# Hybrid block: gated delta rule plus dilated attention, projected with residual

A Trainium2 kernel in Tile, and a series of changes to it. Each change is traced through the code, then its result is given.

The kernel splits inputs and weights into high and low F32R parts and projects them with three matmuls per product, on the tensor engine, into PSUM tiles of `psA`. `conv_proj`, `stage1a` and `inverse` prepare the delta rule in chunks of 64 tokens, and `chain` carries the state through 32 chunks for each pair of heads. `att_half` runs dilated attention in two halves of 1024 queries: `sc` holds scores, `pt` the transposes of their exponentials, `pv` the weighted values, and the three patterns are merged by their minima and sums. The last part multiplies both branches by the output weights and adds the residual. The waits for data come from tracked reads and writes of the tiles, and a slot passes to the next tile of its tag once every access of the earlier tile is finished.

## The inputs

The reference program's inputs, by name, type and shape:

~~~text
x: float32 [1, 2048, 1024]
norm_w: float32 [1, 1024]
w_in: float32 [1, 1024, 4104]
conv_w: float32 [1, 4, 1536]
a_log: float32 [1, 4]
dt_bias: float32 [1, 4]
dn_norm_w: float32 [1, 128]
q_norm_w: float32 [1, 64]
k_norm_w: float32 [1, 64]
rel_bias: float32 [8, 32]
w_out: float32 [1, 1024, 1024]
~~~

## The kernel

This version passes the check below.

~~~python
import math
from contextlib import ExitStack
import numpy as np
import concourse.bass as bass
import concourse.tile as tile
from concourse import mybir
F32 = mybir.dt.float32
F32R = mybir.dt.float32r
AF = mybir.ActivationFunctionType
ALU = mybir.AluOpType
AX = mybir.AxisListType
PSUM = bass.MemoryType.PSUM
DRAM = bass.MemoryType.DRAM
P = 128
S = 2048
D = 1024
KT = 8
NT = 16
EPS = 1e-6
NEG = -1.0e30
CH = 64
PR1A = (400000, 420000)
PE1A = 300000
PRINV = (440000, 760000)
PGATE = 1900000
PRPREP = 1200000
PROUT = 1000000
PJB = 2
SC1 = 3
QB, POB, FBB, PRB = 2, 2, 2, 3
CPE = ((0, 0, 0), (1, 1, 1))
EVE = (1, 1, 1)
PATT0 = 2400000
PSPLIT = 1950000
PATTERNS = ((128, 1), (512, 4), (2048, 16))
N_BUCKETS = 32
MAX_DISTANCE = 2048
def make_consts():
    i = np.arange(P)
    same = (i[:, None] // CH) == (i[None, :] // CH)
    ident = np.eye(P)
    tri = same & (i[:, None] <= i[None, :])
    strict = same & (i[:, None] > i[None, :])
    even = np.repeat((i < CH)[:, None], P, 1)
    odd = ~even
    j = (i % CH)[:, None]
    q = np.arange(CH)[None, :]
    mneg = np.where(q >= j, 0.0, NEG)
    id64 = (q == j)
    return np.concatenate([np.asarray(a, np.float32) for a in (ident, mneg, id64, tri, strict, even, odd)], 1)
def t5_bucket(dist):
    max_exact = N_BUCKETS // 2
    d = np.maximum(dist, 1).astype(np.float64)
    large = max_exact + (np.log(d / max_exact) / math.log(MAX_DISTANCE / max_exact)
                         * (N_BUCKETS - max_exact)).astype(np.int32)
    large = np.minimum(large, N_BUCKETS - 1)
    return np.where(dist < max_exact, dist, large).astype(np.int32)
def make_onehot():
    oh = np.zeros((N_BUCKETS + 1, 3, 256), np.float32)
    step = 191 - np.arange(256)
    ok = (step >= 0) & (step <= 128)
    for p, (_, r) in enumerate(PATTERNS):
        b = t5_bucket(np.clip(step, 0, 128) * r)
        oh[b[ok], p, np.nonzero(ok)[0]] = 1.0
        oh[N_BUCKETS, p, ~ok] = NEG
    return oh.reshape(N_BUCKETS + 1, 768)
def dap(t, off, dims):
    return bass.AP(tensor=t.tensor, offset=t.offset + off, ap=[list(d) for d in dims])
def hybrid(tc, xT, x, norm_w, w_in, conv_w, a_log, dt_bias, dn_norm_w, q_norm_w, k_norm_w,
           rel_bias, w_out, consts, onehot, out):
    nc = tc.nc
    opened = []
    def pool(name, bufs=1, side="left", space=None):
        g = tc.tile_pool(name=name, bufs=bufs, side=side, space=space) if space is not None else \
            tc.tile_pool(name=name, bufs=bufs, side=side)
        p = g.__enter__()
        opened.append(g)
        return p, g
    def close(g):
        opened.remove(g)
        g.__exit__(None, None, None)
    dma = nc.sync.dma_start
    dr, _ = pool("dr", space=DRAM)
    qkvT_d = [[dr.tile([P, 32, 2, CH], F32, name=f"cv{w}{p}") for p in range(2)] for w in range(3)]
    zs_d = dr.tile([S, 512], F32, name="zs_d")
    gate_d = [dr.tile([P, S], F32, name=f"gate{p}") for p in range(4)]
    rows_d = dr.tile([4, 4, S], F32, name="rows_d")
    rstd_d = dr.tile([1, S], F32, name="rstd_d")
    A_d = [dr.tile([2, 16, P, CH], F32, name=f"A{i}") for i in range(2)]
    Es_d = [dr.tile([2, 16, P, CH], F32, name=f"Es{i}") for i in range(2)]
    D0_d = [dr.tile([64, 32, 32], F32, name=f"D0{i}") for i in range(2)]
    qkT_d = [[dr.tile([P, S], F32, name=f"qk{w}{p}") for p in range(4)] for w in range(2)]
    v_d = dr.tile([S, 512], F32, name="v_d")
    y_d = dr.tile([S, 512], F32, name="y_d")
    bs_d = dr.tile([8, 3, 64 * 256], F32, name="bs_d")
    ml_d = [[dr.tile([2, 96, CH], F32, name=f"ml{h}{p}") for p in range(4)] for h in range(2)]
    F_d = [[dr.tile([3, 2, 1024], F32, name=f"F{h}{p}") for p in range(4)] for h in range(2)]
    mx_d = dr.tile([4, P, S], F32, name="mx_d")
    acc_d = dr.tile([S, D], F32, name="acc_d")
    cst, _ = pool("cst")
    cs = cst.tile([P, P + 2 * CH], F32, name="cs")
    ident, mneg, id64 = cs[:, :P], cs[:, P:P + CH], cs[:, P + CH:P + 2 * CH]
    nw = cst.tile([P, KT], F32, name="nw")
    cw = cst.tile([P, 12, 4], F32, name="cw")
    rstd = cst.tile([P, NT], F32, name="rstd")
    mhalf = cst.tile([P, 4], F32, name="mhalf")
    nc.vector.memset(mhalf, -0.5)
    phalf = cst.tile([P, 4], F32, name="phalf")
    nc.vector.memset(phalf, 0.5)
    ba = cst.tile([P, 8, NT], F32, name="ba")
    egl = [cst.tile([P, 64], F32, name=f"egl{i}") for i in range(2)]
    gc_u = cst.tile([P, 64], F32, name="gc_u")
    negc_u = cst.tile([P, 64], F32, name="negc_u")
    etl_u = cst.tile([P, 64], F32, name="etl_u")
    beta_u = cst.tile([P, 64], F32, name="beta_u")
    qw = cst.tile([P, 2], F32, name="qw")
    rs2 = cst.tile([P, NT], F32, name="rs2")
    ssqk = cst.tile([P, 64], F32, name="ssqk")
    sA_u = cst.tile([P, 64], F32, name="sA_u")
    ssqq = cst.tile([P, 64], F32, name="ssqq")
    ssqo = cst.tile([P, 64], F32, name="ssqo")
    xp0, xp0_g = pool("xp0", side="right")
    xp1, xp1_g = pool("xp1", side="left")
    xh, xl = {}, {}
    def alloc_x(tb, p_):
        xh[tb] = p_.tile([P, KT, 512], F32R, name=f"xh{tb % 2}")
        xl[tb] = p_.tile([P, KT, 512], F32R, name=f"xl{tb % 2}")
    for tb in range(4):
        alloc_x(tb, xp0 if tb < 2 else xp1)
    wp, wp_g = pool("wp", side="right")
    psA, psA_g = pool("psA", side="right", space=PSUM)
    def load_w(c0, n, eng, alt=None):
        ws = []
        for hf in range(2):
            raw = wp.tile([P, 4, 260], F32, name="wraw", bufs=2)
            dma(raw[:, :, :n], dap(w_in, hf * 512 * 4104 + c0, [[4104, P], [128 * 4104, 4], [1, n]]))
            if alt is not None and hf:
                wh = alt.tile([P, 4, 260], F32R, name="whz")
                wl = alt.tile([P, 4, 260], F32R, name="wlz")
            else:
                wh = wp.tile([P, 4, 260], F32R, name="wh", bufs=3)
                wl = wp.tile([P, 4, 260], F32R, name="wl", bufs=3)
            nc.scalar.activation(wh[:, :, :n], raw[:, :, :n], AF.Copy)
            eng.tensor_tensor(wl[:, :, :n], raw[:, :, :n], wh[:, :, :n].bitcast(F32), op=ALU.subtract)
            ws += [(wh, wl, k) for k in range(4)]
        return ws
    def proj_tok(ps, ws, tt, n):
        tb, o = divmod(tt, 4)
        for kt in range(KT):
            wh, wl, k = ws[kt]
            sh = xh[tb][:, kt, o * P:(o + 1) * P]
            sl = xl[tb][:, kt, o * P:(o + 1) * P]
            nc.tensor.matmul(ps[:, :n], sh, wh[:, k, :n], start=kt == 0, stop=False)
            nc.tensor.matmul(ps[:, :n], sh, wl[:, k, :n], start=False, stop=False)
            nc.tensor.matmul(ps[:, :n], sl, wh[:, k, :n], start=False, stop=kt == KT - 1)
    def proj_ch(ps, ws, c, tb):
        for kt in range(KT):
            wh, wl, k = ws[kt]
            nc.tensor.matmul(ps, wh[:, k, c * P:(c + 1) * P], xh[tb][:, kt, :], start=kt == 0, stop=False)
            nc.tensor.matmul(ps, wh[:, k, c * P:(c + 1) * P], xl[tb][:, kt, :], start=False, stop=False)
            nc.tensor.matmul(ps, wl[:, k, c * P:(c + 1) * P], xh[tb][:, kt, :], start=False, stop=kt == KT - 1)
    sp0, sp0_g = pool("sp0")
    dma(nw, norm_w)
    dnw_b = sp0.tile([P, P], F32, name="dnw_b")
    wz = [load_w(1536, 260, nc.vector), load_w(1796, 260, nc.vector, sp0)]
    nw_b = nw[:, :, None].to_broadcast([P, KT, P])
    def split_x(tt, p_, bufs):
        tb, o = divmod(tt, 4)
        xr = p_.tile([P, 1024], F32, name="big", bufs=bufs).rearrange("p (k c) -> p k c", k=KT)
        dma(xr, dap(xT, tt * P, [[S, P], [128 * S, KT], [1, P]]))
        nc.vector.tensor_tensor(xr, xr, nw_b, op=ALU.mult)
        hs = xh[tb][:, :, o * P:(o + 1) * P]
        nc.scalar.activation(hs, xr, AF.Copy)
        nc.vector.tensor_tensor(xl[tb][:, :, o * P:(o + 1) * P], xr, hs.bitcast(F32), op=ALU.subtract)
    for tt in range(NT):
        split_x(tt, sp0, 2)
        xn = sp0.tile([P, D], F32, name="xn", bufs=2)
        dma(xn, x[tt * P:(tt + 1) * P, :])
        ssq = sp0.tile([P, 1], F32, name="ssq", bufs=2)
        nc.scalar.activation(xn, xn, AF.Square, accum_out=ssq)
        nc.vector.tensor_scalar(ssq, ssq, 1.0 / D, EPS, op0=ALU.mult, op1=ALU.add)
        nc.gpsimd.tensor_tensor(rstd[:, tt:tt + 1], ssq, mhalf[:, :1], op=ALU.pow)
        zt = sp0.tile([P, 512], F32, name="zt", bufs=2)
        for b in range(2):
            ps = psA.tile([P, 512], F32, name="pj", bufs=PJB)
            proj_tok(ps, wz[b], tt, 260)
            n = 260 if b == 0 else 252
            if tt == 0 and b == 0:
                dma(dnw_b, dap(dn_norm_w, 0, [[0, P], [1, P]]))
                dma(cw, conv_w)
                dma(cs, consts[:, :P + 2 * CH])
                for w, src in enumerate((q_norm_w, k_norm_w)):
                    for s_ in range(2):
                        dma(qw[s_ * CH:(s_ + 1) * CH, w:w + 1], dap(src, 0, [[1, CH], [1, 1]]))
                nc.vector.tensor_scalar(qw[:, 0:1], qw[:, 0:1], 0.125, None, op0=ALU.mult)
            nc.scalar.activation(zt[:, b * 260:b * 260 + n], ps[:, :n], AF.Silu, scale=rstd[:, tt:tt + 1])
            if b:
                nc.vector.tensor_scalar(ba[:, :, tt], ps[:, 252:260], rstd[:, tt:tt + 1], None, op0=ALU.mult)
        nc.gpsimd.tensor_tensor(zt.rearrange("p (h d) -> p h d", h=4), zt.rearrange("p (h d) -> p h d", h=4),
                                dnw_b[:, None, :].to_broadcast([P, 4, P]), op=ALU.mult)
        dma(zs_d[tt * P:(tt + 1) * P, :], zt)
    rb = sp0.tile([N_BUCKETS + 1, 8], F32, name="rb")
    nc.vector.memset(rb, 1.0)
    dma(rb[:N_BUCKETS, :], rel_bias)
    oh = sp0.tile([N_BUCKETS + 1, 768], F32, name="oh")
    dma(oh, onehot)
    bv = sp0.tile([8, 3, 256], F32, name="bv")
    for i in range(2):
        pb = psA.tile([P, 512], F32, name="pm", bufs=1)
        n = 512 - 256 * i
        nc.tensor.matmul(pb[:8, :n], rb, oh[:, i * 512:i * 512 + n], start=True, stop=True)
        nc.vector.tensor_copy(bv.rearrange("p a b -> p (a b)")[:, i * 512:i * 512 + n], pb[:8, :n])
    for i in range(3):
        dma(dap(bs_d, i * 64 * 256, [[3 * 64 * 256, 8], [256, 64], [1, 256]]),
            bv[:, i, None, :].to_broadcast([8, 64, 256]))
    pr = psA.tile([P, 512], F32, name="pm", bufs=1)
    nc.tensor.transpose(pr[:NT, :P], rstd, ident)
    rr = sp0.tile([NT, P], F32, name="rr")
    nc.vector.tensor_copy(rr, pr[:NT, :P])
    dma(dap(rstd_d, 0, [[P, NT], [1, P]]), rr)
    close(sp0_g)
    spc, spc_g = pool("spc")
    rstd_b = spc.tile([P, S], F32, name="rstd_b")
    dma(rstd_b, dap(rstd_d, 0, [[0, P], [1, S]]))
    sp1, sp1_g = pool("sp1")
    msk = sp1.tile([P, 4, P], F32, name="msk")
    dma(msk.rearrange("p a b -> p (a b)"), consts[:, P + 2 * CH:])
    def small(name):
        return sp1.tile([P, 64], F32, name=name)
    bt = ba[:, 0:4, :].rearrange("p h t -> p (h t)")
    at = ba[:, 4:8, :]
    be = small("be")
    nc.scalar.activation(be, bt, AF.Exp, scale=-1.0)
    nc.vector.tensor_scalar(be, be, 1.0, None, op0=ALU.add)
    nc.vector.reciprocal(be, be)
    dtb = sp1.tile([P, 4], F32, name="dtb")
    dma(dtb, dap(dt_bias, 0, [[0, P], [1, 4]]))
    ea = sp1.tile([P, 4], F32, name="ea")
    dma(ea, dap(a_log, 0, [[0, P], [1, 4]]))
    nc.scalar.activation(ea, ea, AF.Exp)
    t_, mt, e_, d_, w_, w2, pl, g_ = (small(n) for n in ("t_", "mt", "e_", "d_", "w_", "w2", "pl", "g_"))
    nc.vector.tensor_tensor(t_.rearrange("p (h t) -> p h t", h=4), at, dtb[:, :, None].to_broadcast([P, 4, NT]),
                            op=ALU.add)
    nc.vector.scalar_tensor_tensor(mt, t_, -1.0, t_, op0=ALU.mult, op1=ALU.min)
    nc.scalar.activation(e_, mt, AF.Exp)
    nc.vector.tensor_scalar(d_, e_, 2.0, None, op0=ALU.add)
    nc.vector.reciprocal(d_, d_)
    nc.vector.tensor_tensor(w_, e_, d_, op=ALU.mult)
    nc.vector.tensor_tensor(w2, w_, w_, op=ALU.mult)
    nc.vector.tensor_scalar(pl, w2, 1.0 / 17, None, op0=ALU.mult)
    for k in (15, 13, 11, 9, 7, 5, 3):
        nc.vector.scalar_tensor_tensor(pl, pl, 1.0 / k, w2, op0=ALU.add, op1=ALU.mult)
    nc.vector.scalar_tensor_tensor(pl, pl, 1.0, w_, op0=ALU.add, op1=ALU.mult)
    nc.vector.tensor_scalar(t_, t_, 0.0, None, op0=ALU.max)
    nc.vector.scalar_tensor_tensor(g_, pl, 2.0, t_, op0=ALU.mult, op1=ALU.add)
    nc.vector.scalar_tensor_tensor(g_.rearrange("p (h t) -> p h t", h=4), g_.rearrange("p (h t) -> p h t", h=4), -1.0,
                                   ea[:, :, None].to_broadcast([P, 4, NT]), op0=ALU.mult, op1=ALU.mult)
    pg = psA.tile([P, 512], F32, name="pm", bufs=1)
    for k in range(4):
        nc.tensor.matmul(pg[:, k * 64:(k + 1) * 64], msk[:, k], g_, start=True, stop=True)
    gct = sp1.tile([P, 2, 64], F32, name="gct")
    nc.vector.tensor_copy(gct, pg[:, :P].rearrange("p (k c) -> p k c", k=2))
    for k in range(2):
        nc.scalar.activation(egl[k], pg[:, (2 + k) * 64:(3 + k) * 64], AF.Exp)
    pt_ = psA.tile([P, 512], F32, name="pm", bufs=1)
    for k, src in enumerate((gct[:, 0], gct[:, 1], be)):
        nc.tensor.transpose(pt_[:64, k * P:(k + 1) * P], src, ident)
    rw = sp1.tile([64, 4, P], F32, name="rw")
    nc.vector.tensor_copy(rw[:, 0:3].rearrange("p k c -> p (k c)"), pt_[:64, :3 * P])
    nc.scalar.activation(rw[:, 3], rw[:, 0], AF.Exp)
    dma(dap(rows_d, 0, [[P, 64], [4 * S, 4], [1, P]]), rw)
    ul = sp1.tile([64, 3, P], F32, name="ul")
    for pair in range(2):
        for k in range(3):
            dma(ul[pair * 32:(pair + 1) * 32, k].rearrange("p (s i) -> p s i", s=2),
                dap(rows_d, (k * 4 + 2 * pair) * S, [[CH, 32], [S, 2], [1, CH]]))
    pu = psA.tile([P, 512], F32, name="pm", bufs=1)
    for k in range(3):
        nc.tensor.transpose(pu[:, k * 64:(k + 1) * 64], ul[:, k], ident[:64, :64])
    nc.vector.tensor_copy(gc_u, pu[:, 0:64])
    nc.scalar.activation(negc_u, pu[:, 0:64], AF.Exp)
    nc.vector.tensor_scalar(negc_u, negc_u, -1.0, None, op0=ALU.mult)
    nc.scalar.activation(etl_u, pu[:, 64:128], AF.Exp)
    nc.vector.tensor_copy(beta_u, pu[:, 128:192])
    nc.vector.scalar_tensor_tensor(rs2, rstd, 1.0 / CH, rstd, op0=ALU.mult, op1=ALU.mult)
    close(sp1_g)
    mid, mid_g = pool("mid", side="right")
    def conv_proj(w, pair):
        ws = load_w(w * 512 + pair * 256, 256, nc.gpsimd)
        for c in range(2):
            ct = w * 4 + pair * 2 + c
            prev = None
            for tb in range(4):
                ps = psA.tile([P, 512], F32, name="pj", bufs=PJB)
                proj_ch(ps, ws, c, tb)
                u = spc.tile([P, 3 + 512], F32, name="cu", bufs=2)
                if tb == 0:
                    nc.vector.memset(u[:, :3], 0.0)
                else:
                    nc.vector.tensor_copy(u[:, :3], prev[:, 512:515])
                prev = u
                nc.vector.tensor_tensor(u[:, 3:], ps, rstd_b[:, tb * 512:(tb + 1) * 512], op=ALU.mult)
                y = spc.tile([P, 512], F32, name="cy", bufs=3)
                nc.scalar.mul(y, u[:, 0:512], cw[:, ct, 0:1])
                for i in range(1, 4):
                    nc.vector.scalar_tensor_tensor(y, u[:, i:i + 512], cw[:, ct, i:i + 1], y,
                                                   op0=ALU.mult, op1=ALU.add)
                nc.scalar.activation(y, y, AF.Silu)
                dma(qkvT_d[w][pair][:, tb * 8:(tb + 1) * 8, c, :], y.rearrange("p (c i) -> p c i", i=CH))
    def gate_proj(tbs, p_, rs):
        for g2 in range(2):
            ws = load_w(3592 + g2 * 256, 256, nc.gpsimd)
            for c in range(2):
                for i, tb in enumerate(tbs):
                    ps = psA.tile([P, 512], F32, name="pj", bufs=PJB)
                    proj_ch(ps, ws, c, tb)
                    y = p_.tile([P, 512], F32, name="cy", bufs=3)
                    nc.vector.tensor_tensor(y, ps, rs[:, i * 512:(i + 1) * 512], op=ALU.mult)
                    nc.scalar.activation(y, y, AF.Silu)
                    dma(gate_d[g2 * 2 + c][:, tb * 512:(tb + 1) * 512], y)
    for pair in range(2):
        conv_proj(1, pair)
    psD, psD_g = pool("psD", space=PSUM)
    def stage1a(pair, c0):
        hf, cc = divmod(c0, 16)
        u0 = pair * 32 + c0
        kT = mid.tile([P, 4, 2, CH], F32, name="kT1", bufs=1)
        dma(kT, qkvT_d[1][pair][:, c0:c0 + 4])
        gcr = mid.tile([P, 4 * CH], F32, name="t0", bufs=2)
        for s_ in range(2):
            dma(gcr[s_ * CH:(s_ + 1) * CH, :],
                dap(rows_d, (2 * pair + s_) * S + c0 * CH, [[0, CH], [1, 256]]))
        kk = psD.tile([P, 4, CH], F32, name="A", bufs=2)
        for u in range(4):
            for s_ in range(2):
                ks = kT[:, u, s_]
                nc.tensor.matmul(kk[s_ * CH:(s_ + 1) * CH, u, :], ks, ks, start=True, stop=True)
        pr0 = tc.cur_priority
        tc.cur_priority = pr0 + PE1A
        a4 = mid.tile([P, 4 * CH], F32, name="t1", bufs=2).rearrange("p (u i) -> p u i", u=4)
        E = mid.tile([P, 4 * CH], F32, name="t2", bufs=3).rearrange("p (u i) -> p u i", u=4)
        for u in range(4):
            nc.vector.tensor_tensor_reduce(out=a4[:, u], in0=kk[:, u], in1=id64, scale=1.0, scalar=0.0,
                                           op0=ALU.mult, op1=ALU.add, accum_out=ssqk[:, u0 + u:u0 + u + 1])
            nc.vector.scalar_tensor_tensor(E[:, u], gcr[:, u * CH:(u + 1) * CH], gc_u[:, u0 + u:u0 + u + 1], mneg,
                                           op0=ALU.subtract, op1=ALU.add)
        nc.scalar.activation(E, E, AF.Exp)
        sA = sA_u[:, u0:u0 + 4]
        nc.vector.tensor_scalar(sA, ssqk[:, u0:u0 + 4], EPS, None, op0=ALU.add)
        nc.vector.reciprocal(sA, sA)
        nc.vector.tensor_tensor(sA, sA, beta_u[:, u0:u0 + 4], op=ALU.mult)
        nc.vector.tensor_tensor(E, E, sA[:, :, None].to_broadcast([P, 4, CH]), op=ALU.mult)
        nc.vector.tensor_tensor(a4, kk, E, op=ALU.mult)
        dma(A_d[hf][pair, cc:cc + 4].rearrange("u p i -> p u i"), a4)
        dma(Es_d[hf][pair, cc:cc + 4].rearrange("u p i -> p u i"), E)
        tc.cur_priority = pr0
    def inverse(hf):
        L = mid.tile([P, 1024], F32, name="big", bufs=3).rearrange("p (a b) -> p a b", a=32)
        Tt = mid.tile([P, 1024], F32, name="big", bufs=3).rearrange("p (a b) -> p a b", a=32)
        pr_ = mid.tile([P, 1024], F32, name="big", bufs=3).rearrange("p (a b) -> p a b", a=32)
        for b in range(2):
            dma(L[b * 64:(b + 1) * 64], dap(A_d[hf], b * (32 * CH + 32), [[CH * CH, 64], [CH, 32], [1, 32]]))
        nc.scalar.mul(L, L, -1.0)
        nc.vector.memset(Tt, 0.0)
        nc.vector.memset(Tt.rearrange("p c i -> p (c i)")[:, 0:1024:33], 1.0)
        for i in range(1, 32):
            nc.vector.tensor_tensor(pr_[:, :i, :i], Tt[:, :i, :i], L[:, None, :i, i].to_broadcast([P, i, i]),
                                    op=ALU.mult)
            nc.vector.tensor_reduce(Tt[:, :i, i], pr_[:, :i, :i], axis=AX.X, op=ALU.add)
        D0 = pr_
        nc.vector.tensor_copy(D0[:64], Tt[:64].rearrange("p c i -> p i c"))
        for b in range(2):
            dma(dap(A_d[hf], b * (32 * CH + 32), [[CH * CH, 64], [CH, 32], [1, 32]]), Tt[b * 64:(b + 1) * 64])
        dma(D0_d[hf].rearrange("m i c -> m (i c)"), D0[:64].rearrange("p i c -> p (i c)"))
    for hf in range(2):
        tc.cur_priority = PR1A[hf]
        for c in range(0, 16, 4):
            for p_ in range(2):
                stage1a(p_, hf * 16 + c)
        tc.cur_priority = PRINV[hf]
        inverse(hf)
    tc.cur_priority = 500000
    for w in (0, 2):
        for pair in range(2):
            conv_proj(w, pair)
    gate_proj((2, 3), spc, rstd_b[:, 1024:])
    close(spc_g)
    close(xp1_g)
    dn, dn_g = pool("dn")
    sg, sg_g = pool("sg", side="right")
    rs0 = sg.tile([P, 1024], F32, name="rs0")
    dma(rs0, dap(rstd_d, 0, [[0, P], [1, 1024]]))
    tc.cur_priority = PGATE
    gate_proj((0, 1), sg, rs0)
    close(sg_g)
    def stage2(pair, c0):
        hf, cc = divmod(c0, 16)
        u0 = pair * 32 + c0
        m0 = pair * 32 + cc * 2
        g = {}
        kT = dn.tile([P, 4, 2, CH], F32, name="kT", bufs=3)
        qT = dn.tile([P, 4, 2, CH], F32, name="qT", bufs=2)
        vT = dn.tile([P, 4, 2, CH], F32, name="vT", bufs=1)
        dma(kT, qkvT_d[1][pair][:, c0:c0 + 4])
        dma(qT, qkvT_d[0][pair][:, c0:c0 + 4])
        dma(vT, qkvT_d[2][pair][:, c0:c0 + 4])
        Qd = dn.tile([P, 4, 2, CH], F32, name="Qd", bufs=3)
        for s_ in range(2):
            dma(Qd[:, :, s_], dap(rows_d, (12 + 2 * pair + s_) * S + c0 * CH, [[0, P], [CH, 4], [1, CH]]))
        nc.gpsimd.tensor_tensor(Qd, Qd, qT, op=ALU.mult)
        E = dn.tile([P, 4, CH], F32, name="E2", bufs=2)
        dma(E, Es_d[hf][pair, cc:cc + 4].rearrange("u p i -> p u i"))
        TT = dn.tile([P, 4, CH], F32, name="TT", bufs=3)
        D0 = dn.tile([P, 4, 32], F32, name="D0t", bufs=2)
        Xs = dn.tile([P, 4, 32], F32, name="Xs", bufs=1)
        dma(TT, A_d[hf][pair, cc:cc + 4].rearrange("u p i -> p u i"))
        for s_ in range(2):
            a = s_ * CH
            dma(D0[a:a + 32], dap(D0_d[hf], (m0 + s_) * 1024, [[32, 32], [2048, 4], [1, 32]]))
        px = psD.tile([P, 2, 4, 32], F32, name="A", bufs=2)
        for u in range(4):
            for s_ in range(2):
                a, b = s_ * CH, s_ * CH + 32
                nc.tensor.matmul(px[b:b + 32, 0, u], TT[a:a + 32, u, 32:64], D0[a:a + 32, u], start=True, stop=True)
        for s_ in range(2):
            b = s_ * CH + 32
            nc.vector.tensor_copy(Xs[b:b + 32], px[b:b + 32, 0])
        for u in range(4):
            for s_ in range(2):
                a, b = s_ * CH, s_ * CH + 32
                nc.tensor.matmul(px[a:a + 32, 1, u], Xs[b:b + 32, u], TT[b:b + 32, u, 32:64], start=True, stop=True)
        for s_ in range(2):
            a = s_ * CH
            nc.scalar.mul(TT[a:a + 32, :, 32:64], px[a:a + 32, 1], -1.0)
        pq = psD.tile([P, 2, 4, CH], F32, name="A", bufs=2)
        for u in range(4):
            for s_ in range(2):
                a = s_ * CH
                kc, qc = kT[:, u, s_], qT[:, u, s_]
                nc.tensor.matmul(pq[a:a + CH, 0, u], kc, qc, start=True, stop=True)
                nc.tensor.matmul(pq[a:a + CH, 1, u], qc, qc, start=True, stop=True)
        at_ = dn.tile([P, 4, CH], F32, name="at_", bufs=3)
        nc.vector.tensor_tensor(at_, pq[:, 0], E, op=ALU.mult)
        for u in range(4):
            nc.vector.tensor_tensor_reduce(out=E[:, u], in0=pq[:, 1, u], in1=id64, scale=1.0, scalar=0.0,
                                           op0=ALU.mult, op1=ALU.add, accum_out=ssqq[:, u0 + u:u0 + u + 1])
        sk = dn.tile([P, 2, 4], F32, name="sk", bufs=2)
        nc.vector.tensor_tensor(sk[:, 0], sA_u[:, u0:u0 + 4], etl_u[:, u0:u0 + 4], op=ALU.mult)
        nc.vector.tensor_scalar(sk[:, 1], ssqk[:, u0:u0 + 4], EPS, None, op0=ALU.add)
        nc.gpsimd.tensor_tensor(sk[:, 1], sk[:, 1], phalf[:, :4], op=ALU.pow)
        Ks = dn.tile([P, 4, P], F32, name="Ks", bufs=3)
        kV = dn.tile([P, 4, P], F32, name="kV", bufs=3)
        for w, (src, dst) in enumerate(((kT, Ks), (vT, kV))):
            tp = psD.tile([P, 4, P], F32, name="A", bufs=2)
            for u in range(4):
                nc.tensor.transpose(tp[:, u], src[:, u].rearrange("p s i -> p (s i)"), ident)
            if w == 0:
                nc.vector.tensor_tensor(dst, tp, sk[:, 0, :, None].to_broadcast([P, 4, P]), op=ALU.mult)
            else:
                for u in range(4):
                    nc.scalar.mul(dst[:, u], tp[:, u], sk[:, 1, u:u + 1])
        o4 = dn.tile([P, 4, P], F32, name="o4", bufs=2)
        return dict(kT=kT, Qd=Qd, TT=TT, at=at_, Ks=Ks, kV=kV, o4=o4)
    VNb = []
    for i in range(2):
        VNb.append([dn.tile([P, 2, P], F32, name=f"VN{i}{j}") for j in range(2)])
        for t in VNb[i]:
            nc.gpsimd.memset(t, 0.0)
    Sst = []
    for pair in range(2):
        s0 = dn.tile([P, 2, P], F32, name=f"S{pair}", bufs=2)
        nc.vector.memset(s0, 0.0)
        Sst.append(s0)
    def chain(pair, c, g):
        u = c % 4
        col = pair * 32 + c
        S0 = Sst[pair]
        pcs = psD.tile([P, 4, P], F32, name="C", bufs=2)
        pc, su = pcs[:, 0:2], pcs[:, 2:4]
        po = psD.tile([P, P], F32, name="O", bufs=1)
        for s_ in range(2):
            nc.tensor.matmul(pc[s_ * CH:(s_ + 1) * CH, 0], g["kT"][:, u, s_], S0[:, s_], start=True, stop=True)
        R = dn.tile([P, P], F32, name="R", bufs=2)
        nc.vector.scalar_tensor_tensor(R, pc[:, 0], negc_u[:, col:col + 1], g["kV"][:, u], op0=ALU.mult, op1=ALU.add)
        for s_ in range(2):
            a = slice(s_ * CH, (s_ + 1) * CH)
            nc.tensor.matmul(pc[a, 1], g["TT"][a, u], R[a], start=True, stop=True)
        VN = VNb[pair][c % 2]
        nc.vector.tensor_copy(VN[:CH, 0], pc[:CH, 1])
        nc.scalar.copy(VN[CH:, 1], pc[CH:, 1])
        nc.tensor.matmul(su, g["Ks"][:, u], VN, start=True, stop=True)
        S1 = dn.tile([P, 2, P], F32, name=f"S{pair}", bufs=2)
        for s_ in range(2):
            h = 2 * pair + s_
            nc.vector.scalar_tensor_tensor(S1[:, s_], S0[:, s_], egl[c % 2][:, h * NT + c // 2:h * NT + c // 2 + 1],
                                           su[:, s_], op0=ALU.mult, op1=ALU.add)
        Sst[pair] = S1
        for s_ in range(2):
            a = slice(s_ * CH, (s_ + 1) * CH)
            nc.tensor.matmul(po[a], g["Qd"][:, u, s_], S0[:, s_], start=True, stop=False)
            nc.tensor.matmul(po[a], g["at"][a, u], VN[a, s_], start=False, stop=True)
        jk = dn.tile([P, P], F32, name="jk", bufs=1)
        nc.scalar.copy(g["o4"][:, u], po)
        nc.scalar.activation(jk, po, AF.Square, accum_out=ssqo[:, col:col + 1])
    def dn_out(pair, c0, g):
        u0 = pair * 32 + c0
        zs = dn.tile([P, 4, P], F32, name="zs", bufs=1)
        for s_ in range(2):
            h = 2 * pair + s_
            dma(zs[s_ * CH:(s_ + 1) * CH], dap(zs_d, c0 * CH * 512 + h * P, [[512, CH], [CH * 512, 4], [1, P]]))
        f = dn.tile([P, 2, 4], F32, name="f", bufs=2)
        nc.vector.tensor_scalar(f[:, 0], ssqq[:, u0:u0 + 4], EPS, EPS * P, op0=ALU.add, op1=ALU.mult)
        nc.vector.scalar_tensor_tensor(f[:, 1], ssqo[:, u0:u0 + 4], 1.0 / P, f[:, 0], op0=ALU.mult, op1=ALU.add)
        nc.gpsimd.tensor_tensor(f[:, 1], f[:, 1], mhalf[:, :4], op=ALU.pow)
        for u in range(4):
            nc.vector.scalar_tensor_tensor(g["o4"][:, u], g["o4"][:, u], f[:, 1, u:u + 1], zs[:, u],
                                           op0=ALU.mult, op1=ALU.mult)
        for s_ in range(2):
            h = 2 * pair + s_
            dma(dap(y_d, c0 * CH * 512 + h * P, [[512, CH], [CH * 512, 4], [1, P]]),
                g["o4"][s_ * CH:(s_ + 1) * CH])
    prio = {"chain": 1000000, "prep": PRPREP, "out": PROUT}
    def at_prio(k, f, *args):
        tc.cur_priority = prio[k]
        r = f(*args)
        prio[k] = tc.cur_priority
        return r
    G = {}
    for p_ in range(2):
        G[p_] = at_prio("prep", stage2, p_, 0)
    for c0 in range(0, 32, 4):
        cur = dict(G)
        for u in range(4):
            for p_ in range(2):
                at_prio("chain", chain, p_, c0 + u, cur[p_])
            if u == 0:
                for p_ in range(2):
                    if c0 + 4 < 32:
                        G[p_] = at_prio("prep", stage2, p_, c0 + 4)
        for p_ in range(2):
            at_prio("out", dn_out, p_, c0, cur[p_])
    close(psD_g)
    close(dn_g)
    late = []
    def att_post(w, g2, tt, ps):
        qn = mid.tile([P, 4 * CH], F32, name="t2", bufs=3)
        nc.scalar.copy(qn, ps)
        qn = qn.rearrange("p (h d) -> p h d", h=4)
        sq = mid.tile([P, 4 * CH], F32, name="t0", bufs=2).rearrange("p (h d) -> p h d", h=4)
        nc.gpsimd.tensor_tensor(sq, qn, qn, op=ALU.mult)
        ss = mid.tile([P, 4], F32, name="ss", bufs=4)
        nc.vector.tensor_reduce(ss, sq, axis=AX.X, op=ALU.add)
        nc.vector.tensor_scalar(ss, ss, rs2[:, tt:tt + 1], EPS, op0=ALU.mult, op1=ALU.add)
        nc.gpsimd.tensor_tensor(ss, ss, mhalf[:, :4], op=ALU.pow)
        nc.vector.tensor_scalar(ss, ss, rstd[:, tt:tt + 1], None, op0=ALU.mult)
        nc.vector.tensor_tensor(qn, qn, ss[:, :, None].to_broadcast([P, 4, CH]), op=ALU.mult)
        def rest():
            pt = psA.tile([P, 2, P], F32, name="pm", bufs=1)
            for j in range(2):
                nc.tensor.transpose(pt[:, j, :], qn[:, 2 * j:2 * j + 2, :].rearrange("p h d -> p (h d)"), ident)
            qs = mid.tile([P, 2, P], F32, name="qs", bufs=2)
            nc.scalar.mul(qs, pt, qw[:, w:w + 1])
            for j in range(2):
                dma(qkT_d[w][2 * g2 + j][:, tt * P:(tt + 1) * P], qs[:, j, :])
        late.append(rest)
    def att_proj(hf):
        for g2 in range(2):
            for w in (1, 0, 2):
                ws = load_w(2056 + w * 512 + g2 * 256, 256, nc.gpsimd)
                for tt in range(hf * 8, hf * 8 + 8):
                    ps = psA.tile([P, 512], F32, name="pj", bufs=PJB)
                    proj_tok(ps, ws, tt, 256)
                    ps = ps[:, :256]
                    if w == 2:
                        vs = mid.tile([P, 4 * CH], F32, name="t1", bufs=2)
                        nc.scalar.mul(vs, ps, rstd[:, tt:tt + 1])
                        dma(v_d[tt * P:(tt + 1) * P, g2 * 256:(g2 + 1) * 256], vs)
                        late.append(lambda: None)
                    else:
                        att_post(w, g2, tt, ps)
                    while len(late) > 2:
                        late.pop(0)()
        while late:
            late.pop(0)()
    tc.cur_priority = 2000000
    att_proj(0)
    tc.cur_priority = 2500000
    for tb in (2, 3):
        alloc_x(tb, xp0)
        tc.cur_priority = PSPLIT
        for o in range(4):
            split_x(tb * 4 + o, mid, 3)
    tc.cur_priority = 2500000
    att_proj(1)
    turn = {}
    def att_half(at, kbuf, psT, psX, hf, p):
        R3 = (1, 4, 16)
        T0 = hf * 1024
        nk = 1024 * (hf + 1)
        q1 = at.tile([P, 1024], F32, name="q1", bufs=QB)
        k1 = kbuf[p % 2] if hf else kbuf[0][:, p % 2 * 1024:(p % 2 + 1) * 1024]
        dma(q1, qkT_d[0][p][:, T0:T0 + 1024])
        dma(k1, qkT_d[1][p][:, :nk])
        bias = at.tile([P, 3, 192], F32, name="bias", bufs=2)
        for s_ in range(2):
            for i in range(3):
                dma(bias[s_ * CH:(s_ + 1) * CH, i],
                    dap(bs_d, ((2 * p + s_) * 3 + i) * 64 * 256 + 63, [[255, CH], [1, 192]]))
        ml = at.tile([P, 3, 2, 16], F32, name="ml", bufs=2)
        ops = []
        def psum(name, ring, nbuf):
            i = turn[name] = turn.get(name, -1) + 1
            ps = ring[i % len(ring)] if hf else psT
            return ps.tile([P, 384], F32, name=name, bufs=nbuf if ps is psT else 1)
        def block(pat, unit, subs, tr, cps, plan, V, pv, c0):
            sc = psum("sc", (psT, psT, psX) if SC1 == 3 else (psT,), 2)
            lo = 0
            off = []
            for q, k, e in subs:
                w = k.shape[1]
                for s_ in range(2):
                    a = slice(s_ * CH, (s_ + 1) * CH)
                    nc.tensor.matmul(sc[a, lo:lo + w], q[a], k[a], start=True, stop=True)
                off.append((lo, w, e))
                lo += w
            pr = at.tile([P, 384], F32, name="pr", bufs=PRB)
            for lo, w, i in off:
                nm = ml[:, pat, 0, unit + i:unit + i + 1]
                nc.vector.tensor_tensor_reduce(out=pr[:, lo:lo + w], in0=sc[:, lo:lo + w], in1=bias[:, pat, 192 - w:],
                                               scale=-1.0, scalar=-NEG, op0=ALU.add, op1=ALU.min, accum_out=nm)
                nc.scalar.activation(pr[:, lo:lo + w], pr[:, lo:lo + w], AF.Exp, bias=nm, scale=-1.0,
                                     accum_out=ml[:, pat, 1, unit + i:unit + i + 1])
            pt = psum("pt", (psT,), 2).rearrange("p (a b) -> p a b", a=3)
            pT = PT[turn["pt"] % len(PT)]
            for i, (lo, w) in enumerate(tr):
                nc.tensor.transpose(pt[:w, i], pr[:, lo:lo + w], ident)
            for i, rows, sl in cps:
                par = unit // 2 % 2
                eng = CPE[par][0 if rows == A_ else 1 + (rows == H)]
                (nc.scalar.copy if eng else nc.vector.tensor_copy)(pT[rows, sl], pt[rows, i])
            for j, (vt, sl, col) in enumerate(plan):
                w = (sl.stop - sl.start) * CH
                st, sp = (True, True) if col is not None else (j == 0, j == len(plan) - 1)
                c1 = c0 + (col or 0)
                for s_ in range(2):
                    a = slice(s_ * CH, (s_ + 1) * CH)
                    nc.tensor.matmul(pv[a, c1:c1 + w], V[:, vt, a], pT[:, sl, a], start=st, stop=sp)
        L, H, A_ = slice(0, 64), slice(64, P), slice(0, P)
        for pat, r in enumerate(R3):
            q, k = (t_.rearrange("p (i c) -> p c i", c=r) for t_ in (q1, k1))
            op = at.tile([P, 1024], F32, name=f"op{pat}", bufs=2)
            ops.append(op)
            V = None
            for tg in range(8):
                pv = PV
                if pat < 2:
                    ntc = 8 // r
                    c, tl = divmod(tg, ntc)
                    t = hf * ntc + tl
                    tf = max(hf * ntc - 1, 0)
                    nv = (hf + 1) * ntc - tf
                    if r == 1 and tl % 4 == 0:
                        v0 = max(t - 1, 0)
                        n = t + 4 - v0
                        V = at.tile([P, 8, P], F32, name="V", bufs=2)
                        dma(V[:, :n], dap(v_d, v0 * P * 512 + p * P, [[512, P], [P * 512, n], [1, P]]))
                        vo = -v0
                    elif r == 4 and tl == 0:
                        V = at.tile([P, 8, P], F32, name="V", bufs=2)
                        dma(V[:, :nv], dap(v_d, (c + tf * P * r) * 512 + p * P, [[r * 512, P], [r * P * 512, nv], [1, P]]))
                        vo = -tf
                    qc, kc = q[:, c], k[:, c]
                    qe, qo = qc[:, tl * P:tl * P + 64], qc[:, tl * P + 64:(tl + 1) * P]
                    b = t * P
                    if t == 0:
                        subs = ((qe, kc[:, 0:64], 0), (qo, kc[:, 0:128], 1))
                        tr = ((0, 64), (64, P))
                        cps = ((1, A_, 3), (0, L, 2))
                        plan = ((vo, slice(2, 4), None),)
                    else:
                        subs = ((qe, kc[:, b - P:b + 64], 0), (qo, kc[:, b - 64:b + P], 1))
                        tr = ((0, P), (P, P), (2 * P, P))
                        cps = ((slice(0, 3, 2), A_, slice(0, 4, 3)), (1, H, 1), (1, L, 2))
                        plan = ((t - 1 + vo, slice(0, 2), None), (t + vo, slice(2, 4), None))
                else:
                    c = 2 * tg
                    if tg % 4 == 0:
                        V = at.tile([P, 8, P], F32, name="V", bufs=2)
                        if hf == 0:
                            for e in range(2):
                                dma(V[(1 - e) * 64:(2 - e) * 64, :4],
                                    dap(v_d, (c + e) * 512 + p * P, [[r * 512, 64], [2 * 512, 4], [1, P]]))
                        else:
                            dma(V, dap(v_d, c * 512 + p * P, [[r * 512, P], [512, 8], [1, P]]))
                    subs = [(q[:, c + e], k[:, c + e], e) for e in range(2)]
                    if hf == 0:
                        subs.reverse()
                        tr = ((0, P),)
                        cps = ((0, H, 1), (0, L, 2))
                        plan = ((tg % 4, slice(1, 3), None),)
                    else:
                        tr = ((0, P), (P, P))
                        cps = ((slice(0, 2), A_, slice(0, 4, 3)),)
                        i0 = 2 * (tg % 4)
                        plan = ((i0, slice(0, 1), 0), (i0 + 1, slice(3, 4), CH))
                block(pat, tg * 2, subs, tr, cps, plan, V, pv, tg % 4 * P)
                if tg % 2:
                    c0 = (tg - 1) % 4 * P
                    (nc.scalar.copy if EVE[pat] else nc.vector.tensor_copy)(op[:, (tg - 1) * P:(tg + 1) * P],
                                                                            pv[:, c0:c0 + 2 * P])
        mp = psum("pt", (psT,), 2)
        nc.tensor.transpose(mp[:96, :P], ml.rearrange("p a i b -> p (a i b)"), ident)
        mr = at.tile([96, P], F32, name="mr")
        nc.vector.tensor_copy(mr, mp[:96, :P])
        mld = ml_d[hf][p]
        dma(dap(mld, 0, [[CH, 96], [96 * CH, 2], [1, CH]]), mr.rearrange("p (s q) -> p s q", s=2))
        mm = at.tile([32, 3, 2, CH], F32, name="mm")
        for pat, r in enumerate(R3):
            n = CH // r
            for s_ in range(2):
                dma(mm[s_ * 16:(s_ + 1) * 16, pat].rearrange("p i (c j) -> p (i c) j", c=r),
                    dap(mld, s_ * 96 * CH + pat * 2048, [[n, 16], [1024 // r, 2 * r], [1, n]]))
        def nat(i, pat):
            return mm[:, pat, i].rearrange("p (c j) -> p j c", c=R3[pat])
        def shp(ap, pat):
            return ap.rearrange("p (j c) -> p j c", c=R3[pat])
        M = at.tile([32, CH], F32, name="M")
        e = at.tile([32, 3, CH], F32, name="e")
        lt = at.tile([32, CH], F32, name="lt")
        lp = at.tile([32, CH], F32, name="lp")
        nc.vector.tensor_tensor(shp(M, 1), shp(mm[:, 0, 0], 1), nat(0, 1), op=ALU.min)
        nc.vector.tensor_tensor(shp(M, 2), shp(M, 2), nat(0, 2), op=ALU.min)
        for pat in range(3):
            nc.vector.tensor_tensor(shp(e[:, pat], pat), shp(M, pat), nat(0, pat), op=ALU.subtract)
        nc.scalar.activation(e, e, AF.Exp)
        nc.vector.tensor_tensor(lt, e[:, 0], mm[:, 0, 1], op=ALU.mult)
        for pat in (1, 2):
            nc.vector.tensor_tensor(shp(lp, pat), shp(e[:, pat], pat), nat(1, pat), op=ALU.mult)
            nc.vector.tensor_tensor(lt, lt, lp, op=ALU.add)
        nc.vector.reciprocal(lt, lt)
        nc.vector.tensor_tensor(e, e, lt[:, None, :].to_broadcast([32, 3, CH]), op=ALU.mult)
        Fd = F_d[hf][p]
        dma(dap(Fd, 0, [[CH, 32], [2 * 1024, 3], [1, CH]]), e)
        for qd in range(2):
            Fb = at.tile([P, 3, 512], F32, name="Fb", bufs=FBB)
            for s_ in range(2):
                dma(Fb[s_ * CH:(s_ + 1) * CH], dap(Fd, s_ * 1024 + qd * 512, [[0, CH], [2 * 1024, 3], [1, 512]]))
            gt = at.tile([P, 512], F32, name="gt", bufs=2)
            gsl = slice(T0 + qd * 512, T0 + (qd + 1) * 512)
            dma(gt, gate_d[p][:, gsl])
            nc.vector.tensor_tensor(Fb[:, 0], Fb[:, 0], ops[0][:, qd * 512:(qd + 1) * 512], op=ALU.mult)
            for pat, r in ((1, 4), (2, 16)):
                n = 512 // r
                src = ops[pat].rearrange("p (c j) -> p j c", c=r)[:, qd * n:(qd + 1) * n]
                nc.vector.tensor_tensor(shp(Fb[:, pat], pat), shp(Fb[:, pat], pat), src, op=ALU.mult)
                nc.vector.tensor_tensor(Fb[:, 0], Fb[:, 0], Fb[:, pat], op=ALU.add)
            nc.gpsimd.tensor_tensor(gt, gt, Fb[:, 0], op=ALU.mult)
            dma(mx_d[p, :, gsl], gt)
    at, at_g = pool("at")
    psT, psT_g = pool("psT", space=PSUM)
    K0 = at.tile([P, S], F32, name="K0")
    PV = psT.tile([P, 512], F32, name="pv", bufs=1)
    PT = [at.tile([P, 4, P], F32, name=f"pT{i}") for i in range(3)]
    for t in PT:
        nc.gpsimd.memset(t[:CH, 1], 0.0)
        nc.gpsimd.memset(t[CH:, 2], 0.0)
    tc.cur_priority = PATT0
    for p in range(4):
        att_half(at, [K0], psT, None, 0, p)
    close(mid_g)
    close(wp_g)
    close(xp0_g)
    close(psA_g)
    psX, psX_g = pool("psX", side="right", space=PSUM)
    tc.cur_priority = 3500000
    wo, wo_g = pool("wo", side="right")
    K1 = wo.tile([P, S], F32, name="K1")
    W = []
    for kt in range(KT):
        raw = wo.tile([P, D], F32, name="res", bufs=2)
        dma(raw, w_out[kt * P:(kt + 1) * P, :])
        wh = wo.tile([P, D], F32R, name=f"woh{kt}")
        wl = wo.tile([P, D], F32R, name=f"wol{kt}")
        nc.scalar.activation(wh, raw, AF.Copy)
        nc.vector.tensor_tensor(wl, raw, wh.bitcast(F32), op=ALU.subtract)
        W.append((wh, wl))
    def out_split(src, n, name="mh", bufs=3):
        mh = wo.tile([P, n, P], F32R, name=name, bufs=bufs)
        mlo = wo.tile([P, n, P], F32R, name=name + "l", bufs=bufs)
        nc.scalar.copy(mh, src)
        nc.vector.tensor_tensor(mlo, src, mh.bitcast(F32), op=ALU.subtract)
        return mh, mlo
    def out_mm(ps, bufs, tt, ops, res_src, dst):
        sl = slice(tt * P, (tt + 1) * P)
        res = wo.tile([P, D], F32, name="res", bufs=2)
        dma(res, res_src[sl, :])
        for b in range(2):
            cs_ = slice(b * 512, (b + 1) * 512)
            po = ps.tile([P, 512], F32, name="po", bufs=bufs)
            for i, (h, l, (wh, wl)) in enumerate(ops):
                nc.tensor.matmul(po, h, wh[:, cs_], start=i == 0, stop=False)
                nc.tensor.matmul(po, h, wl[:, cs_], start=False, stop=False)
                nc.tensor.matmul(po, l, wh[:, cs_], start=False, stop=i == len(ops) - 1)
            nc.vector.tensor_tensor(res[:, cs_], po, res[:, cs_], op=ALU.add)
        dma(dst[sl, :], res)
    def dn_ops(ps, name, bufs, tt):
        yt = wo.tile([P, 512], F32, name="yt", bufs=3)
        dma(yt, y_d[tt * P:(tt + 1) * P, :])
        yT = ps.tile([P, 512], F32, name=name, bufs=bufs).rearrange("p (k c) -> p k c", k=4)
        for k in range(4):
            nc.tensor.transpose(yT[:, k], yt[:, k * P:(k + 1) * P], ident)
        h, l = out_split(yT, 4)
        return [(h[:, k], l[:, k], W[k]) for k in range(4)]
    def att_ops(tt, n):
        mt = wo.tile([P, 512], F32, name="yt", bufs=3).rearrange("p (k c) -> p k c", k=4)
        dma(mt[:, :n], mx_d[:n, :, tt * P:(tt + 1) * P].rearrange("k p c -> p k c"))
        h, l = out_split(mt[:, :n], 4) if n == 4 else out_split(mt[:, :n], n, "mq", 3)
        return [(h[:, i], l[:, i], W[4 + i]) for i in range(n)]
    def last_ops(t0):
        mt = wo.tile([P, 512], F32, name="yt", bufs=3).rearrange("p (k c) -> p k c", k=4)
        dma(mt.rearrange("p a b -> p (a b)"), mx_d[3, :, t0 * P:(t0 + 4) * P])
        h, l = out_split(mt, 4, "mw", 2)
        return [[(h[:, i], l[:, i], W[7])] for i in range(4)]
    Q1, Q2 = range(8, 11), range(11, 16)
    tc.cur_priority = 4000000
    for tt in list(range(8)) + list(Q2):
        out_mm(psX, POB, tt, dn_ops(psX, "po", POB, tt), x, acc_d)
    tc.cur_priority = 5000000
    for p in range(4):
        att_half(at, [K0, K1], psT, psX, 1, p)
    tc.cur_priority = 6000000
    for tt in range(8):
        out_mm(psX, POB, tt, att_ops(tt, 4), acc_d, out)
    for tt in Q2:
        out_mm(psX, POB, tt, att_ops(tt, 3), acc_d, acc_d)
    close(psX_g)
    close(psT_g)
    psO, psO_g = pool("psO2", space=PSUM)
    q1 = [dn_ops(psO, "yT", 1, tt) + att_ops(tt, 3) for tt in Q1]
    last = last_ops(8) + last_ops(12)
    for tt, o in zip(Q1, q1):
        out_mm(psO, 7, tt, o + last[tt - 8], x, out)
    for tt in Q2:
        out_mm(psO, 7, tt, last[tt - 8], acc_d, out)
    for g in reversed(list(opened)):
        close(g)
def kernel(x, norm_w, w_in, conv_w, a_log, dt_bias, dn_norm_w, q_norm_w, k_norm_w, rel_bias, w_out):
    import concourse.bacc as _bacc
    from concourse.bass_utils import run_bass_kernel_spmd as _run
    f = np.ascontiguousarray
    arrays = dict(
        xT=f(np.asarray(x)[0].T), x=f(np.asarray(x)[0]),
        norm_w=f(np.asarray(norm_w)[0].reshape(KT, P).T), w_in=f(np.asarray(w_in)[0]),
        conv_w=f(np.asarray(conv_w)[0].reshape(4, 12, P).transpose(2, 1, 0)),
        a_log=f(a_log), dt_bias=f(dt_bias), dn_norm_w=f(dn_norm_w), q_norm_w=f(q_norm_w), k_norm_w=f(k_norm_w),
        rel_bias=f(np.asarray(rel_bias).T), w_out=f(np.asarray(w_out)[0]),
        consts=make_consts(), onehot=make_onehot())
    nc = _bacc.Bacc("TRN2", target_bir_lowering=False, num_devices=1)
    args = {k: nc.dram_tensor("in_" + k, a.shape, mybir.dt.from_np(a.dtype), kind="ExternalInput").ap()
            for k, a in arrays.items()}
    out = nc.dram_tensor("out_0_dram", (S, D), F32, kind="ExternalOutput").ap()
    with tile.TileContext(nc, schedule_with_timeline_sim=True) as tc:
        hybrid(tc, **args, out=out)
    r = _run(nc, [{"in_" + k: a for k, a in arrays.items()}], core_ids=[0])
    return np.asarray(r.results[0]["out_0_dram"]).reshape(1, S, D)
~~~

## The check

Each version is built for the chip and then run in the instruction-level simulator with its race detector on. The run must end, and the outputs must be finite and agree with the reference within bounds. A version can fail by a data race (a PSUM bank conflict among them), a semaphore race, a deadlock, NaN or inf, wrong values, a read of memory that it has not written, or a refusal by the build. The simulator fills memory that was never written with NaN and refuses most reads of bytes that still belong to an earlier tile. Tile gives a tile its slot at its first write; tiles of one tag take their slots in the order in which the code first writes them, while other ready work may be reordered; a deadlock over slots is found when the kernel is built.

## Change 1, to the kernel above

~~~diff
--- before.py
+++ after.py
@@ -26,10 +26,9 @@
 PRPREP = 1200000
 PROUT = 1000000
 PJB = 2
-SC1 = 3
-QB, POB, FBB, PRB = 2, 2, 2, 3
-CPE = ((0, 0, 0), (1, 1, 1))
-EVE = (1, 1, 1)
+QB, POB, FBB, PRB = 2, 1, 2, 3
+CPE = ((0, 1, 0), (1, 0, 1))
+EVE = (0, 0, 0)
 PATT0 = 2400000
 PSPLIT = 1950000
 PATTERNS = ((128, 1), (512, 4), (2048, 16))
@@ -608,12 +607,12 @@
                     dap(bs_d, ((2 * p + s_) * 3 + i) * 64 * 256 + 63, [[255, CH], [1, 192]]))
         ml = at.tile([P, 3, 2, 16], F32, name="ml", bufs=2)
         ops = []
-        def psum(name, ring, nbuf):
+        def psum(name, ring):
             i = turn[name] = turn.get(name, -1) + 1
             ps = ring[i % len(ring)] if hf else psT
-            return ps.tile([P, 384], F32, name=name, bufs=nbuf if ps is psT else 1)
+            return ps.tile([P, 384], F32, name=name, bufs=sum(r is ps for r in ring) if hf else len(ring) - 1)
         def block(pat, unit, subs, tr, cps, plan, V, pv, c0):
-            sc = psum("sc", (psT, psT, psX) if SC1 == 3 else (psT,), 2)
+            sc = psum("sc", (psT, psT, psX))
             lo = 0
             off = []
             for q, k, e in subs:
@@ -630,7 +629,7 @@
                                                scale=-1.0, scalar=-NEG, op0=ALU.add, op1=ALU.min, accum_out=nm)
                 nc.scalar.activation(pr[:, lo:lo + w], pr[:, lo:lo + w], AF.Exp, bias=nm, scale=-1.0,
                                      accum_out=ml[:, pat, 1, unit + i:unit + i + 1])
-            pt = psum("pt", (psT,), 2).rearrange("p (a b) -> p a b", a=3)
+            pt = psum("pt", (psT, psX)).rearrange("p (a b) -> p a b", a=3)
             pT = PT[turn["pt"] % len(PT)]
             for i, (lo, w) in enumerate(tr):
                 nc.tensor.transpose(pt[:w, i], pr[:, lo:lo + w], ident)
@@ -652,7 +651,8 @@
             ops.append(op)
             V = None
             for tg in range(8):
-                pv = PV
+                if tg % 4 == 0:
+                    pv = psT.tile([P, 512], F32, name="pv", bufs=2)
                 if pat < 2:
                     ntc = 8 // r
                     c, tl = divmod(tg, ntc)
@@ -704,11 +704,9 @@
                         i0 = 2 * (tg % 4)
                         plan = ((i0, slice(0, 1), 0), (i0 + 1, slice(3, 4), CH))
                 block(pat, tg * 2, subs, tr, cps, plan, V, pv, tg % 4 * P)
-                if tg % 2:
-                    c0 = (tg - 1) % 4 * P
-                    (nc.scalar.copy if EVE[pat] else nc.vector.tensor_copy)(op[:, (tg - 1) * P:(tg + 1) * P],
-                                                                            pv[:, c0:c0 + 2 * P])
-        mp = psum("pt", (psT,), 2)
+                if tg % 4 == 3:
+                    (nc.scalar.copy if EVE[pat] else nc.vector.tensor_copy)(op[:, (tg - 3) * P:(tg + 1) * P], pv)
+        mp = psum("pt", (psT, psX))
         nc.tensor.transpose(mp[:96, :P], ml.rearrange("p a i b -> p (a i b)"), ident)
         mr = at.tile([96, P], F32, name="mr")
         nc.vector.tensor_copy(mr, mp[:96, :P])
@@ -759,7 +757,6 @@
     at, at_g = pool("at")
     psT, psT_g = pool("psT", space=PSUM)
     K0 = at.tile([P, S], F32, name="K0")
-    PV = psT.tile([P, 512], F32, name="pv", bufs=1)
     PT = [at.tile([P, 4, P], F32, name=f"pT{i}") for i in range(3)]
     for t in PT:
         nc.gpsimd.memset(t[:CH, 1], 0.0)
~~~

The change allocates `pv` per four blocks with two buffers, evacuates it whole, alternates `pt` between `psT` and `psX`, sets `POB` to 1 and reassigns copy engines. Two things are to be checked: whether `psT` with `psA`, and later with `psX`, stays within eight PSUM banks, and whether every column of `pv` holds its finished sum when it is copied into `op`.

With `hf` 0, `len(ring) - 1` gives `sc` 2 buffers and `pt` 1. With `hf` 1, `sum(r is ps for r in ring)` gives `sc` 2 in `psT` and 1 in `psX`, and `pt` 1 in each, so every tag keeps one count per pool. `psT` is then 2 + 1 + 2 = 5 banks. `psA` has `pj` 2 and `pm` 1; `psX` has `sc`, `pt` and `po` at 1 each. Either neighbour makes 8. The single `po` slot passes on after `out_split` has read `yT`, and after each sum is added into `res`, so no wait runs backwards.

Block `tg` writes 128 columns at `tg % 4 * P` on both partition halves. The Trainium skill's page "PSUM — Partial Sum Buffer" says that a starting matmul clears written-bits of the bank, not data, so finished columns survive the next block. The copy at `tg % 4 == 3` waits for all four blocks' matmuls, and the second tile after it waits for the copy.

Verdict: it passes the check.

Result: the version passed the check.

## Change 2, to the kernel above

~~~diff
--- before.py
+++ after.py
@@ -652,7 +652,8 @@
             ops.append(op)
             V = None
             for tg in range(8):
-                pv = PV
+                if tg % 4 == 0:
+                    pv = psT.tile([P, 512], F32, name="pv", bufs=2)
                 if pat < 2:
                     ntc = 8 // r
                     c, tl = divmod(tg, ntc)
~~~

The change replaces the shared `PV` in `att_half` with a `pv` tile allocated every four blocks with `bufs=2`, leaving the `PV` declaration in place. Two things are to be checked: whether `psT`, with `pv` declared at both counts, fits the eight PSUM banks beside `psA` and `psX`, and whether each `pv` tile's column pairs are copied to `op` before its slot is reused.

`PV = psT.tile([P, 512], F32, name="pv", bufs=1)` still stands before the first attention half. The name serves as tag, and a tag has one slot count in its pool, here 1. The first `att_half` then executes `pv = psT.tile([P, 512], F32, name="pv", bufs=2)` at `tg` 0 of pattern 0. It asks the same tag of the same pool for 2 slots, and the two counts contradict each other.

There is a second fault in the banks. With two `pv` buffers `psT` needs 2 for `sc`, 2 for `pt` and 2 for `pv`, so 6, and `psA` holds 3, which makes 9 against 8. The contradiction is met first: it shows at the call itself, whereas a pool's banks can be summed only after every call that may add a tag.

The copies would be in order, since each odd `tg` evacuates its pair of 128-column blocks and the slot's next tile waits for them. The build already stops at the `pv` call.

Verdict: the build refuses it.

Result: the version was refused by the build.

~~~text
AssertionError: In a pool, same tags must have the same bufs, align_bytes and offset, but bufs 2 != 1 or align_bytes 32 != 32 or offset None != None for pv
  line 864, in kernel: hybrid(tc, **args, out=out)
  line 770, in hybrid: att_half(at, [K0], psT, None, 0, p)
  line 656, in att_half: pv = psT.tile([P, 512], F32, name="pv", bufs=2)
~~~

## Change 3, to the kernel above

~~~diff
--- before.py
+++ after.py
@@ -25,13 +25,15 @@
 PGATE = 1900000
 PRPREP = 1200000
 PROUT = 1000000
+VNE = 0
+SUM = 0
 PJB = 2
 SC1 = 3
 QB, POB, FBB, PRB = 2, 2, 2, 3
 CPE = ((0, 0, 0), (1, 1, 1))
 EVE = (1, 1, 1)
 PATT0 = 2400000
-PSPLIT = 1950000
+PSPLIT = 2500000
 PATTERNS = ((128, 1), (512, 4), (2048, 16))
 N_BUCKETS = 32
 MAX_DISTANCE = 2048
~~~

The change adds two constants, `VNE` and `SUM`, that no line uses, and raises `PSPLIT` from 1950000 to 2500000, the priority `att_proj(1)` starts from. Two things are to be checked: whether the `split_x` writes into the reallocated `xh` and `xl` tiles stay ordered after their old readers and before `att_proj(1)`, and whether the slots of `mid` and `xp0` can still be granted without deadlock.

`alloc_x` gives `tb` 2 the names `xh0` and `xl0` and `tb` 3 the names `xh1` and `xl1`, each with one slot in `xp0`. Those slots belong to `tb` 0 and 1, whose last readers are the `proj_tok` matmuls of `att_proj(0)` for `tt` 0 to 7. The first `split_x` write into each new tile waits for their release. `att_proj(1)` reads the new tiles for `tt` 8 to 15, a read after a write, so its matmuls wait for the split. `PSPLIT` only ranks ready instructions and removes none of these edges.

In `mid`, the tag `big` has 3 slots. `inverse` takes three tiles in each of two calls, then `split_x` takes eight, with the same count. The earlier tiles are freed by work in `inverse` alone. An `xr` tile is freed by its copy and subtraction, which wait for `att_proj(0)`; that takes `t0`, `t1`, `t2`, `ss` and `qs` from `mid` and never `big`. No wait leads back to itself, and `VNE` and `SUM` allocate nothing.

Verdict: it passes the check.

Result: the version passed the check.

## Change 4, on top of change 1

~~~diff
--- before.py
+++ after.py
@@ -26,9 +26,10 @@
 PRPREP = 1200000
 PROUT = 1000000
 PJB = 2
-QB, POB, FBB, PRB = 2, 1, 2, 3
-CPE = ((0, 1, 0), (1, 0, 1))
-EVE = (0, 0, 0)
+SC1 = 3
+QB, POB, FBB, PRB = 2, 2, 2, 3
+CPE = ((0, 0, 0), (1, 1, 1))
+EVE = (1, 1, 1)
 PATT0 = 2400000
 PSPLIT = 1950000
 PATTERNS = ((128, 1), (512, 4), (2048, 16))
~~~

The change restores `POB` to 2 and the earlier `CPE` and `EVE` engine choices, and adds an unused `SC1`, while `psum` and `pv` keep their newer form. Two things are to be checked: whether `po` at two buffers fits in `psX` beside `sc`, `pt` and the tags of `psT` within eight PSUM banks, and whether the scalar-engine copies of `pv` follow its last matmul.

In the version it starts from, `psum` gives `sc` 2 buffers and `pt` 1 in `psT`, and `pv` has 2, so `psT` occupies 5 banks. It remains open while `psX` is in use, which leaves 3 of the 8. In the second half the ring `(psT, psT, psX)` puts `sc` into `psX` with 1 buffer, and `(psT, psX)` puts `pt` there with 1. `po` comes from `psX` with `POB`, now 2, through `out_mm` and `dn_ops`. Each buffer is padded to a bank, so `psX` needs 1 + 1 + 2 = 4 banks where 3 are free.

The scalar copies are sound. `EVE` of 1 selects `nc.scalar.copy`, reached at `tg % 4 == 3` after the fourth `block` call; it reads all of `pv` and so waits for the matmuls of the four blocks.

What fails is the space: 5 and 4 make 9 banks, and `psX` cannot be laid out beside `psT`.

Verdict: the build refuses it.

Result: the version was refused by the build.

~~~text
ValueError: Not enough space for pool "psX" with 8 kb per partition, max_allocated=0 in MemoryType.PSUM. There was 3 banks left
  Pool allocated at kernel.py:76
  line 861, in kernel: hybrid(tc, **args, out=out)
  line 844, in hybrid: close(g)
  line 81, in close: g.__exit__(None, None, None)
~~~

## Change 5, to the kernel above

~~~diff
--- before.py
+++ after.py
@@ -132,7 +132,7 @@
     def load_w(c0, n, eng, alt=None):
         ws = []
         for hf in range(2):
-            raw = wp.tile([P, 4, 260], F32, name="wraw", bufs=2)
+            raw = (wp if alt is None else alt).tile([P, 4, 260], F32, name="wraw", bufs=2)
             dma(raw[:, :, :n], dap(w_in, hf * 512 * 4104 + c0, [[4104, P], [128 * 4104, 4], [1, n]]))
             if alt is not None and hf:
                 wh = alt.tile([P, 4, 260], F32R, name="whz")
@@ -144,15 +144,14 @@
             eng.tensor_tensor(wl[:, :, :n], raw[:, :, :n], wh[:, :, :n].bitcast(F32), op=ALU.subtract)
             ws += [(wh, wl, k) for k in range(4)]
         return ws
-    def proj_tok(ps, ws, tt, n):
+    def proj_tok(ps, ws, tt, n, by_part=False):
         tb, o = divmod(tt, 4)
-        for kt in range(KT):
-            wh, wl, k = ws[kt]
-            sh = xh[tb][:, kt, o * P:(o + 1) * P]
-            sl = xl[tb][:, kt, o * P:(o + 1) * P]
-            nc.tensor.matmul(ps[:, :n], sh, wh[:, k, :n], start=kt == 0, stop=False)
-            nc.tensor.matmul(ps[:, :n], sh, wl[:, k, :n], start=False, stop=False)
-            nc.tensor.matmul(ps[:, :n], sl, wh[:, k, :n], start=False, stop=kt == KT - 1)
+        jobs = [(kt, x_, w_) for kt in range(KT) for x_, w_ in ((xh, 0), (xh, 1), (xl, 0))]
+        if by_part:
+            jobs = [jobs[3 * kt + i] for i in (0, 2, 1) for kt in range(KT)]
+        for j, (kt, x_, w_) in enumerate(jobs):
+            w = ws[kt][w_][:, ws[kt][2], :n]
+            nc.tensor.matmul(ps[:, :n], x_[tb][:, kt, o * P:(o + 1) * P], w, start=j == 0, stop=j == len(jobs) - 1)
     def proj_ch(ps, ws, c, tb):
         for kt in range(KT):
             wh, wl, k = ws[kt]
~~~

The change takes `wraw` from `alt` when one is passed, and rewrites `proj_tok` as a job list with an optional `by_part` order. Two things are to be checked: whether `sp0`, with two `wraw` buffers added, fits in SBUF beside `cst`, `xp0`, `xp1` and `wp`, and whether the job list pairs the same operands with `start` on the first and `stop` on the last matmul.

Open together with `sp0` are `cst` with 4544 bytes per partition, small tiles padded to 32, `xp0` and `xp1` with four tiles of 16384 each, so 65536 apiece, and `wp`. The first `load_w` passes no `alt`, so `wp` keeps `wraw` 2 × 4160 beside `wh` and `wl` at 3 × 4160 each: 33280. These make 168896.

`sp0` holds `dnw_b` 512, `whz` and `wlz` 8320, `big` 8192, `xn` 8192, `ssq` 64, `zt` 4096, `rb` 32, `oh` 3072, `bv` 3072 and `rr` 512, together 36064. The second `load_w` now adds `wraw` 2 × 4160 and brings it to 44384. The total is 213280 bytes. The Trainium skill's page "SBUF — State Buffer" gives about 208 KiB usable, 212992 bytes, so `sp0` does not fit.

The job list itself is right: per `kt` it pairs `xh` with `wh`, `xh` with `wl` and `xl` with `wh`, 24 jobs, `start` at `j` 0 and `stop` at 23.

Verdict: the build refuses it.

Result: the version was refused by the build.

~~~text
ValueError: Not enough space for pool "sp0" with 43.34375 kb per partition, max_allocated=0 in MemoryType.SB. There was 42.90625 kb per partition left
  Pool allocated at kernel.py:76
  line 862, in kernel: hybrid(tc, **args, out=out)
  line 845, in hybrid: close(g)
  line 81, in close: g.__exit__(None, None, None)
~~~
